# A change to a kernel

A Trainium2 kernel in raw Bass. Each change is traced through the code before it is run; then its result is given, and at the end why.

## The inputs

From the reference program:

~~~python
D_MODEL = 2048
BATCH = 1
SEQ = 256
DEPTH = 2
N_A_LAYERS = max(DEPTH // 2, 1)
N_B_LAYERS = DEPTH - N_A_LAYERS
SSM_EXPAND = 2
D_INNER = SSM_EXPAND * D_MODEL
SSM_HEAD_DIM = 64
SSM_HEADS = D_INNER // SSM_HEAD_DIM
SSM_GROUPS = 8
D_STATE = 128
D_CONV = 4
CHUNK = 128
GN = SSM_GROUPS * D_STATE
CONV_DIM = D_INNER + 2 * GN
D_IN_PROJ = D_INNER + CONV_DIM + SSM_HEADS
ATT_HEAD_DIM = 64
ATT_HEADS = D_MODEL // ATT_HEAD_DIM
KV_HEADS = 4
Q_PER_KV = ATT_HEADS // KV_HEADS
Q_WIDTH = ATT_HEADS * ATT_HEAD_DIM
KV_WIDTH = KV_HEADS * ATT_HEAD_DIM
WINDOW = 128
ROT_DIM = ATT_HEAD_DIM // 4
ROPE_THETA = 500000.0
ALPHA = (2.0 * DEPTH) ** 0.25
BETA = (8.0 * DEPTH) ** -0.25
EPS = 1e-5
DEPTH_2 = 1
N_MIXERS = 2
GRID_W = 64
NA_HEADS = 16
NA_HEAD_DIM = D_MODEL // NA_HEADS
WIN_H = 8
WIN_W = 16
ML_PROJ_FACTOR = 2
ML_INNER = ML_PROJ_FACTOR * D_MODEL
ML_HEADS = 4
ML_HEAD_DIM = ML_INNER // ML_HEADS
ML_QKV_BLOCK = 4
ML_CONV_K = 4
ML_CHUNK = 64
MLP_HIDDEN = 4 * D_MODEL
def setup_inputs(seed=0):
    out = dict(first_inputs(seed))
    for name, value in second_inputs(seed + 1).items():
        if name != "x":
            out[name + "_2"] = value
    return out
def setup_inputs(seed=0):
    import zlib
    import numpy as np
    out = dict(_drawn_inputs(seed))
    spreads = {}
    factors = {'a_conv_b': 5.252,
     'a_norm_w': 7.383,
     'kv_b': 8.0,
     'b_q_bias': 8.0,
     'b_sinks': 8.0,
     'norm_mix_2': 7.775,
     'norm_mlp_2': 9.415,
     'na_q_gain_2': 8.0,
     'na_k_gain_2': 8.0,
     'na_rel_bias_2': 2.903}
    for name, (base, spread) in spreads.items():
        noise = np.random.default_rng([zlib.crc32(name.encode()), seed]).standard_normal(out[name].shape)
        drawn = base * np.exp(spread * noise) if base else spread * noise
        out[name] = __import__('jax').numpy.asarray(drawn.astype(out[name].dtype))
    for name, factor in factors.items():
        out[name] = (out[name] * factor).astype(out[name].dtype)
    return out
~~~

## The kernel

This version passes the check below. Parts that the changes do not touch are left out, as marked.

~~~python
from contextlib import ExitStack
import numpy as np
import concourse.bass as bass
from concourse import mybir
F32 = mybir.dt.float32
F32R = mybir.dt.float32r
I32 = mybir.dt.int32
ALU = mybir.AluOpType
ACT = mybir.ActivationFunctionType
AX_X = mybir.AxisListType.X
P = 128
T = 256
TT = T // P
D = 2048
KT = D // P
PANEL = 512
LINE = 4 * PANEL
NB = PANEL // P
RING = 4
UPP = KT // 2
ENTRY_AHEAD = 3
NEG = -1e30
INNER = 2 * D
HD = 64
SSM_HEADS = INNER // HD
GROUPS = 8
HPG = SSM_HEADS // GROUPS
PAIRS = HPG // 2
CONV_DIM = INNER + 2 * GROUPS * P
CONV_TILES = CONV_DIM // P
XS_TILES = INNER // P
B_TILE0, C_TILE0 = XS_TILES, XS_TILES + GROUPS
BC_PANELS = 2 * GROUPS * P // PANEL
Z_BANKS = (0, 4)
SUM_AT, SPREAD_AT, NORMED_AT = 4, 7, 7
LAST_NORMED = 9
# ... lines 37 to 42 stand in the diff
AH = D // HD
KVH = 4
QPK = AH // KVH
GATE_UNITS = D // PANEL * UPP
AP = AH // 2
# ... lines 48 to 58 left out
ROT = HD // 4
HALF = ROT // 2
ROPE_THETA = 500000.0
SWA_SCALE = HD ** -0.5
NH = 16
ND = D // NH
GW = 64
ROWS = T // GW
WW, WH = 16, 8
NA_SCALE = ND ** -0.5
BW = 2 * WW - 1
PADW = 2 * GW
DIAGS = 2 * ROWS - 1
KEPT_DIAGS = DIAGS - 1
HIDDEN = 4 * D
NV_UNITS = D // PANEL * UPP
NSLOTS = NV_UNITS + UPP
TURN_Q, TURN_K = 3, 5
NH_LATE = 3 * NH // 4
# ... lines 78 to 83 stand in the diff
          ("q", D // PANEL, UPP), ("gate", D // PANEL, UPP), ("wo", D // PANEL, UPP), ("nq", D // PANEL, UPP),
          ("nk", D // PANEL, UPP), ("nv", D // PANEL, UPP), ("no", D // PANEL, UPP),
          ("mlp", QUARTERS * 8, UPP)]
# ... lines 87 to 91 left out
class Steps:
    def __init__(self, sem):
        self.sem, self.n, self.dyn = sem, 0, 0
    def done(self, ins):
        ins.then_inc(self.sem, 1)
        self.n += 1
        return self.n + self.dyn
    def wait(self, eng, value):
        eng.wait_ge(self.sem, value)
    def enter(self, i, per):
        self.saved = (self.n, self.dyn, per)
        self.dyn = self.dyn + i * per
    def leave(self, times):
        n, dyn, per = self.saved
        assert self.n - n == per, (self.n - n, per)
        self.n, self.dyn = n + per * times, dyn
SMALL = 14
def program(nc, xT, x, pos, conv_w, conv_b, dt_bias, a_log, d_skip, norm_w, w_in, w_out, kv_w, kv_b, b_in,
# ... lines 110 to 112 left out
    with es:
        sems = {}
        def S(name):
            if name not in sems:
                sems[name] = es.enter_context(nc.semaphore(name))
            return sems[name]
        cursor = [16512]
        def place(name, shape, dt=F32, at=None):
            size = 4 * int(np.prod(shape[1:]))
            size = (size + 31) // 32 * 32
            if at is None:
                at = cursor[0]
                cursor[0] += size
            assert at + size <= 229344, (name, at, size)
            return nc.alloc_sbuf_tensor_at(name, list(shape), dt, offset=at)
# ... lines 128 to 132 left out
        g2col = place("g2col", [P, KT])
        b2col = place("b2col", [P, KT])
        padrow = place("padrow", [DIAGS * NH, PADW])
        align(LINE)
# ... lines 137 to 144 stand in the diff
        bcol = place("bcol", [P, 2, KT])
        rcol = place("rcol", [P, 2, KT])
# ... lines 147 to 151 left out
        posi = place("posi", [P, TT], I32)
        cs = place("cs", [P, 2, TT, HALF])
# ... lines 154 to 157 left out
        halfpi = place("halfpi", [P, 1])
        ssq = place("ssq", [P, TT])
        rsq = place("rsq", [P, TT])
# ... lines 161 to 164 left out
        xtok = place("xtok", [P, TT, D])
        R = cursor[0]
        cursor[0] = xtok_at
        xc = place("xc", [P, 2, 2, PANEL])
        zs = place("zs", [P, NB, T])
        CBs = place("CBs", [P, 2, 3 * P])
        assert cursor[0] <= R
        cursor[0] = R
        xbc = place("xbc", [P, CONV_TILES, T])
        yl = place("yl", [P, XS_TILES, T], F32R, at=R)
# ... lines 175 to 180 stand in the diff
        ms2 = place("ms2", [P, TT])
        rs2 = place("rs2", [P, TT])
# ... lines 183 to 194 left out
        wdt = place("wdt", [P, KT, SSM_HEADS], at=a0)
        wdr = place("wdr", [P, KT, 2 * SSM_HEADS], F32R, at=a0 + 4096)
# ... lines 197 to 203 stand in the diff
        gT = place("gT", [P, KT, T])
        kvt = place("kvt", [P, TT, PANEL])
        kd = place("kd", [P, TT, KVH, 2, HD])
        oT = place("oT", [P, KT, T])
# ... lines 208 to 216 left out
        xtmp = place("xtmp", [P, 2, 2, T])
        mx, nm, skd, rs, esk, rden = (place(name, [P, AP, TT, 2]) for name in ("mx", "nm", "skd", "rs", "esk", "rden"))
        assert cursor[0] <= 229344, cursor[0]
        cursor[0] = R
        nqt = place("nqt", [P, TT, D])
        nkt = place("nkt", [P, TT, D])
        bias = place("bias", [P, NH, KEPT_DIAGS * GW])
# ... lines 224 to 238 left out
        oraw = [place(f"oraw{n}", [P, 2, T], at=R + 16384 + 8192 + 2048 * n if n < 4 else nsq_at + 2048 * (n - 4))
                for n in range(NH_LATE // 2)]
        cursor[0] = R + 16384 + 32768
        ah = place("ah", [P, KT, T], F32R)
        al = place("al", [P, KT, T], F32R)
        rl = place("rl", [P, 2, NB, T])
        sq = place("sq", [P, NB, T])
        assert cursor[0] <= 229344, cursor[0]
        ps = es.enter_context(nc.psum_tensor("ps", [P, 8, PANEL], F32))
        bias_dram = nc.dram_tensor("bias_scratch", [DIAGS * NH, GW, PADW], F32, kind="Internal").ap()
        cum_dram = nc.dram_tensor("cum_scratch", [SSM_HEADS, T], F32, kind="Internal").ap()
        def tile(t, n, k=1):
            if isinstance(n, int):
                v = t[:, n:n + k, :]
            else:
                v = t[:, bass.ds(n, k), :]
            return v.rearrange("p a b -> p (a b)")
        def cols(t, n, w):
            return t[:, n:n + w] if isinstance(n, int) else t[:, bass.ds(n, w)]
# ... lines 258 to 261 left out
        def split_hi(act, u, dyn):
            act.wait_ge(S(f"landed{u % RING}"), 16 * (u // RING + 1) + dyn * (16 * 8 // RING))
            if u >= RING:
                act.wait_ge(S("unit_done"), u + 1 - RING + dyn * 8)
            act.activation(whi[:, u % RING], raw[:, u % RING], ACT.Copy).then_inc(S("hi_ready"), 1)
        def split_lo(dve, u, dyn):
            dve.wait_ge(S("hi_ready"), u + 1 + dyn * 8)
            dve.tensor_tensor(wlo[:, u % RING], raw[:, u % RING], whi[:, u % RING].bitcast(F32),
                              ALU.subtract).then_inc(S("lo_ready"), 1)
        def feature_unit(pe, u, dyn, c, bank, ah, al):
            pe.wait_ge(S("lo_ready"), u + 1 + dyn * 8)
            for t in range(2):
                k = 2 * c + t
                for n in range(NB):
                    o = ps[:, bank + n // 2, (n % 2) * T:(n % 2 + 1) * T]
                    w_h = whi[:, u % RING, t, n * P:(n + 1) * P]
                    w_l = wlo[:, u % RING, t, n * P:(n + 1) * P]
# ... lines 279 to 284 stand in the diff
            for t in range(2):
                k = 2 * c + t
                for m in range(TT):
                    o = ps[:, bank + m, :]
                    x_h = ah[:, k, m * P:(m + 1) * P]
                    x_l = al[:, k, m * P:(m + 1) * P]
                    pe.matmul(o, x_h, whi[:, u % RING, t, :], start=(k == 0), stop=False)
                    pe.matmul(o, x_h, wlo[:, u % RING, t, :], start=False, stop=False)
                    last = pe.matmul(o, x_l, whi[:, u % RING, t, :], start=False, stop=(k == kts - 1))
            last.then_inc(S("unit_done"), 1)
        def token_tail(pe, u, c, bank, ah, al, kts):
            pe.wait_ge(S("lo_ready"), u + 2)
# ... lines 297 to 310 left out
        XBC, Z, OUT, KV, Q, GATE = (UNIT0[n] for n in ("xbc", "z", "out", "kv", "q", "gate"))
        WO, NQ, NK, NV, NO, MLP = (UNIT0[n] for n in ("wo", "nq", "nk", "nv", "no", "mlp"))
        END = UNITS
        L_KV, L_Q, L_GATE, L_WO, L_NQ, L_NK, L_NV, L_NO, L_MLP = 0, 1, 5, 9, 13, 17, 21, 25, 29
        ACC_BASE = (CONV_DIM // PANEL // 2 + 2, CONV_DIM // PANEL // 2 + 2)
        def rows2(w):
            return w.rearrange("(u t p) n -> u p t n", t=2, p=P)
        def wait(eng, name, value):
            if not isinstance(value, int) or value > 0:
                eng.wait_ge(S(name), value)
        block = es.enter_context(nc.Block())
        @block.sync
        def _(sp):
# ... lines 324 to 365 left out
            with sp.Fori(0, QUARTERS) as q:
# ... lines 367 to 369 left out
                with sp.Fori(0, 4) as i:
                    for c in range(UPP):
                        rows = w2[bass.ds(q * D + c * 2 * P, 2 * P), bass.ds(i * PANEL, PANEL)]
# ... lines 373 to 379 left out
        def _(pool):
# ... lines 381 to 412 left out
            pool.affine_select(out=e2[:], in_=e2[:], compare_op=ALU.is_ge, fill=0.0, base=HD - 1,
                               pattern=[[-1, P]], channel_multiplier=HD).then_inc(S("const_ready"), 1)
# ... lines 415 to 422 stand in the diff
                                   zs[:, 2:4, :].rearrange("p a b -> p (a b)"), ALU.add).then_inc(S("sq_half"), 1)
                pool.wait_ge(S("sq_half"), i + 1)
                pool.tensor_tensor(zs[:, 0, :], zs[:, 0, :], zs[:, 1, :], ALU.add).then_inc(S("sq_summed"), 1)
# ... lines 426 to 431 left out
            pool.wait_ge(S("ms_read"), GROUPS)
            for m in range(TT):
                pool.dma_start(xtok[:, m, :], x[m * P:(m + 1) * P, :]).then_inc(S("xtok_in"), 16)
# ... lines 435 to 454 left out
                    pool.tensor_tensor(rsq[:], rsq[:], rsq[:], ALU.mult).then_inc(S("rsq_ready"), 1)
# ... lines 456 to 459 left out
            def norm_rows(layer, first, every, sem):
                for n in range(NORM_PIECES):
                    pool.wait_ge(S("unit_done"), first + every * n)
                    at = n // 2 * PANEL
                    src = (ln_g, ln_b)[n % 2]
                    pool.dma_start(lnrow[:, n % 2, at:at + PANEL],
                                   src[layer:layer + 1, at:at + PANEL].to_broadcast([P, PANEL])).then_inc(S(f"{sem}{n // 2}"), 16)
            for n in range(D // PANEL):
                pool.wait_ge(S("unit_done"), KV + 4 + 2 * n)
                src = q_bias[n * PANEL:(n + 1) * PANEL].rearrange("(a n) -> a n", a=1)
# ... lines 470 to 474 left out
            def neighbour_bias(half, n):
                src = bass.AP(bias_dram.tensor, (n + 1 - half) * NH * GW * PADW + GW - 1,
# ... lines 477 to 479 left out
            def columns_kept(half, first):
                pool.wait_ge(S("nrs_ready" if half else "rx_ready"), 1)
                pool.wait_ge(S(f"bias_in{half}"), 16 * KEPT_DIAGS)
                for n in range(NH // HEADS_KEPT):
                    v = bias[half * GW:(half + 1) * GW, n * HEADS_KEPT:(n + 1) * HEADS_KEPT]\
                        .rearrange("p h (i c) -> p (h i) c", c=GW)
                    rows = HEADS_KEPT * KEPT_DIAGS
                    pool.wait_ge(S("unit_done"), first + 2 * n)
                    lo = v[:, :, 0:GW - WW]
                    a = g.done(pool.affine_select(out=lo, in_=lo, compare_op=ALU.is_ge, fill=NEG, base=WW // 2,
                                                  pattern=[[0, rows], [1, GW - WW]], channel_multiplier=-1))
                    pool.wait_ge(S("unit_done"), first + 2 * n + 1)
                    g.wait(pool, a)
                    hi = v[:, :, WW:]
                    g.done(pool.affine_select(out=hi, in_=hi, compare_op=ALU.is_ge, fill=NEG, base=WW // 2 - 1 - WW,
# ... lines 495 to 501 stand in the diff
            ln_rstd(1)
            for n in range(KEPT_DIAGS):
                pool.wait_ge(S("unit_done"), NQ + UPP + 2 * n)
# ... lines 505 to 520 left out
        def _(act):
# ... lines 522 to 556 left out
            act.activation(dv["dlo"][:], ps[SSM_HEADS:P, 4, 0:T], ACT.Copy).then_inc(S("dlo_ready"), 1)
# ... lines 558 to 561 left out
            act.activation(dv["nab"][:], dv["nab"][:], ACT.Ln, bias=ones[0:SSM_HEADS]).then_inc(S("ln_ready"), 1)
# ... lines 563 to 573 stand in the diff
                half = p // 2
# ... lines 575 to 578 left out
                for e in range(2):
# ... lines 580 to 582 left out
                    last = act.activation(Dm[:, p % 2, e, T:], row[:, P:T], ACT.Relu, scale=-1.0,
                                          bias=cumc[:, 1, h:h + 1])
# ... lines 585 to 587 left out
                act.activation(v, v, ACT.Exp, scale=-1.0).then_inc(S("exp_done"), 1)
# ... lines 589 to 615 left out
            for c in range(2 * UPP):
                split_hi(act, OUT + RING + c, 0)
                if c == 1:
                    output_hi(GROUPS - 2)
                if c == 2:
# ... lines 621 to 627 stand in the diff
                act.wait_ge(S("xt_mm"), UPP * (prod // 2) + kp + 1)
                wait(act, "x_ready", UPP * prod + kp - 1 if kp > 1 or prod else 0)
                for n in range(2):
                    k = 2 * kp + n
                    last = act.activation(xtmp[:, kp % 2, n, :], ps[:, 4 + kp % 4, n * T:(n + 1) * T], ACT.Identity,
                                          bias=shift[:, k:k + 1], scale=gain[:, k:k + 1])
# ... lines 634 to 648 left out
            def turned(kp):
                act.wait_ge(S("xt_mm"), UPP * 2 + kp + 1)
                for n in range(2):
                    k = 2 * kp + n
                    last = act.activation(xh[:, k, :], ps[:, 4 + kp % 4, n * T:(n + 1) * T], ACT.Copy,
                                          scale=rcol[:, 1, k:k + 1])
# ... lines 655 to 664 left out
            def queries_by_feature(p):
                act.wait_ge(S("q_mm"), p + 1)
                act.activation(qT[:, p % 2, :], ps[:, 6, 0:T], ACT.Copy).then_inc(S("q_turned"), 1)
# ... lines 668 to 674 left out
            def weights_by_key(p, e):
                act.wait_ge(S("pt_ready"), 2 * p + e + 1)
                wait(act, "o_done", p)
                act.activation(PTm[:, e], ps[:, 6, 0:3 * P], ACT.Copy).then_inc(S("pts_ready"), 1)
            def output_kept(p):
                act.wait_ge(S("o_done"), p + 1)
# ... lines 681 to 687 stand in the diff
                    keys_by_feature(0)
# ... lines 689 to 714 left out
            def rows(dst, n, u0, l0):
# ... lines 716 to 736 left out
            def v_rows(n):
# ... lines 738 to 740 left out
                for m in range(TT):
                    last = act.activation(nqt[:, m, n * PANEL:(n + 1) * PANEL], ps[:, 2 * par + m, :], ACT.Copy,
                                          scale=rx[:, m:m + 1])
# ... lines 744 to 757 left out
            def n_out(h):
                act.wait_ge(S("no_mm"), h + 1)
                src = ps[:, 7, (h % 2) * T:(h % 2 + 1) * T]
                if h < NH_LATE:
                    act.activation(oraw[h // 2][:, h % 2, :], src, ACT.Copy).then_inc(S("no_read"), 1)
                else:
# ... lines 764 to 770 stand in the diff
                    v_rows(j // UPP - 1)
                split_hi(act, NV + RING + j, 0)
                if j == NV_UNITS - 1:
                    act.wait_ge(S("unit_done"), NO)
# ... lines 775 to 794 left out
            for c in range(UPP):
                split_hi(act, NO + 3 * UPP + RING + c, 0)
                if 0 < c < UPP - 1:
                    turned(c - 1)
# ... lines 799 to 833 stand in the diff
        @block.tensor
        def _(pe):
            def acc_free(par, k):
                pe.wait_ge(S(f"acc_free{par}"), k + 1)
# ... lines 838 to 842 left out
            pe.wait_ge(S("small_in"), 16 * SMALL)
            pe.matmul(ps[:, 7, 0:XS_TILES], e2[:], d2[:], start=True, stop=True).then_inc(S("dcol_mm"), 1)
            pe.wait_ge(S("wdl_ready"), 1)
            for n, a_ in enumerate((xh, xl)):
                for k in range(KT):
# ... lines 848 to 863 stand in the diff
                pe.wait_ge(S(name + "_ready"), 1)
                for c in range(2):
                    o = (2 * n + c) * SSM_HEADS
# ... lines 867 to 873 stand in the diff
                    pe.wait_ge(S("cb_read"), g)
                o, b, c = ps[:, 2 if g else 7, :], xbc[:, B_TILE0 + g, :], xbc[:, C_TILE0 + g, :]
                pe.matmul(o[:, 0:T], b[:, 0:P], c, start=True, stop=True, skip_group_check=True)
                pe.matmul(o[:, T:3 * P], b[:, P:T], c[:, P:T], start=False, stop=True,
                          skip_group_check=True).then_inc(S("cb_ready"), 1)
            def inputs_turned(g, c):
                pe.wait_ge(S("silu_done"), BC_PANELS + g + 1)
# ... lines 881 to 914 left out
            def group(g):
                y_at = Y_AT if g else FIRST_Y_AT
                for j in range(UPP):
# ... lines 918 to 937 left out
                    if g > 0:
                        if j == SUM_AT:
# ... lines 940 to 945 stand in the diff
                group(g)
            def out_pair(i, first, last=False):
                for par in range(2):
                    acc_free(par, CONV_DIM // PANEL // 2 + i)
                    if first and par == 0:
                        pe.wait_ge(S("z_read"), GROUPS - 1)
                    if first and par == 1:
                        pe.wait_ge(S("y_read"), PAIRS * GROUPS)
# ... lines 954 to 1149 left out
            def x3_turned(kp):
                pe.wait_ge(S("x3_ready"), kp // 2 + 1)
# ... lines 1152 to 1154 left out
            for c in range(UPP):
                token_unit(pe, NO + 3 * UPP + c, 0, c, 2 * par, xh, xl, KT)
                if 0 < c < UPP - 1:
                    x3_turned(c - 1)
# ... lines 1159 to 1178 stand in the diff
            dve.sem_inc(S("acc_free0"), 1)
            dve.sem_inc(S("acc_free1"), 1)
            for c in range(4):
                dve.wait_ge(S("xh_ready"), c + 1)
                dve.tensor_tensor(xl[:, 4 * c:4 * c + 4, :], xin[:, 4 * c:4 * c + 4, :],
                                  xh[:, 4 * c:4 * c + 4, :].bitcast(F32), ALU.subtract).then_inc(S("xl_ready"), 1)
# ... lines 1185 to 1188 left out
            dve.tensor_tensor(wdr[:, :, SSM_HEADS:], wdt[:], wdr[:, :, 0:SSM_HEADS].bitcast(F32),
                              ALU.subtract).then_inc(S("wdl_ready"), 1)
            for c in range(RING, UPP):
                split_lo(dve, RING + c, 0)
            dve.wait_ge(S("dcol_mm"), 1)
# ... lines 1194 to 1205 stand in the diff
                        else:
                            d.wait(dve, st[n])
                            v = xbc[:, bass.ds(t, 1), k:T].rearrange("p a b -> p (a b)")
                            ins = dve.scalar_tensor_tensor(v, src[:, 0:T - k], wk, v, ALU.mult, ALU.add)
                        if k < KCONV - 1:
                            st[n] = d.done(ins)
# ... lines 1212 to 1224 stand in the diff
                if more:
                    for c in range(UPP):
                        split_lo(dve, RING + UPP * (n + 1) + c, dyn)
# ... lines 1228 to 1240 left out
            dve.tensor_tensor_scan(dv["cum"][:], dv["one"][:], dv["da"][:], 0.0, ALU.mult, ALU.add)\
               .then_inc(S("cum_ready"), 1)
            for c in range(UPP):
# ... lines 1244 to 1279 stand in the diff
                    dve.wait_ge(S("m_ready"), PAIRS * (g - 1))
                dve.tensor_tensor(CBs[:, g % 2], ps[:, 2 if g else 7, 0:3 * P], mask01[:], ALU.mult).then_inc(S("cb_read"), 1)
            def inputs_scaled(g, c):
# ... lines 1283 to 1285 left out
                src = ps[:, 6, :].rearrange("p (h d) -> p h d", d=HD)
                scale = dtt[:, c, g * HPG:(g + 1) * HPG].unsqueeze(2).to_broadcast([P, HPG, HD])
# ... lines 1288 to 1352 left out
            def residual(i, m, par):
# ... lines 1354 to 1356 left out
                if m == TT - 1:
                    dve.sem_inc(S(f"acc_free{par}"), 1)
                return d.done(dve.bn_stats(stats[:, m, bass.ds(i, 1), :].rearrange("p a b -> p (a b)"), v))
# ... lines 1360 to 1368 stand in the diff
                        gated_rows(GROUPS - 1)
                    if first and c == 2:
                        output_lo(GROUPS - 2)
# ... lines 1372 to 1381 left out
                dve.wait_ge(S("unit_done"), OUT + 2 * UPP * (par + 1) + i * 4 * UPP)
                for m in range(TT):
                    residual(i * 2 + par, m, par)
            def last_rows(n, end, par):
                for m in range(TT):
                    if m == 0:
                        dve.wait_ge(S("first_rows_done"), n + 1)
                    else:
                        dve.wait_ge(S("unit_done"), end)
# ... lines 1391 to 1397 left out
            def xhat(n, m, at):
                if at == 0:
                    dve.wait_ge(S("rstd_ready"), TT * n + m + 1)
                v = xtok[:, m, at * PANEL:(at + 1) * PANEL]
                last = dve.tensor_scalar(v, v, mv[:, m, 0:1], rstd[:, m:m + 1], ALU.subtract, ALU.mult)
                if m == TT - 1:
# ... lines 1404 to 1414 stand in the diff
                scaled(prod, 0, UPP * n)
                xhat(n, 0, 3)
# ... lines 1417 to 1427 left out
            def turned(kp):
                dve.wait_ge(S("xh_turned"), kp + 1)
# ... lines 1430 to 1513 left out
            def gated(n):
                dve.wait_ge(S("o_read"), 2 * n + 2)
                par = (L_GATE + n // 2) % 2
                dve.wait_ge(S(f"acc_free{par}"), 1 + ACC_BASE[par] + (L_GATE + n // 2) // 2 + 1)
                dve.tensor_tensor(tile(oT, 2 * n, 2), tile(oT, 2 * n, 2), tile(gT, 2 * n, 2), ALU.mult)\
# ... lines 1519 to 1526 stand in the diff
                    query_panel(j // UPP)
# ... lines 1528 to 1621 left out
            def n_out(h):
# ... lines 1623 to 1626 left out
                if h % 2:
                    dve.wait_ge(S("no_read"), h + 1)
# ... lines 1629 to 1636 stand in the diff
                if j == 2:
# ... lines 1638 to 1658 left out
            for n in range(D // PANEL):
# ... lines 1660 to 1665 left out
                dve.wait_ge(S("unit_done"), NO + (n + 1) * UPP)
# ... lines 1667 to 1669 left out
                dve.sem_inc(S(f"acc_free{par}"), 1)
                dve.sem_inc(S("x3_ready"), 1)
            split_lo(dve, MLP + RING - 1, 0)
# ... lines 1673 to 1726 stand in the diff
    a = {name: np.asarray(value) for name, value in inputs.items()}
    copy = np.ascontiguousarray
# ... lines 1729 to 1750 left out
~~~

## The check

Each version is built for the chip and then run in the instruction-level simulator with its race detector on. The run must end, and the outputs must be finite and agree with the reference within bounds. A version can fail by a data race, a semaphore race, a deadlock, NaN or inf, wrong values, a read of memory that it has not written, or a refusal by the build. The simulator fills memory that was never written with NaN and refuses most reads of bytes that still belong to an earlier tile.

## Change 1, to the kernel above

~~~diff
--- before.py
+++ after.py
@@ -37,6 +37,8 @@
 FIRST_Y_AT, Y_AT = (4, 5, 6, 7), (1, 3, 5, 7)
 FIRST_WEIGHTED_AT = (0, 2, 4, 5, 7)
 KCONV = 4
+CONV_PANELS = CONV_DIM // PANEL
+WIDE0, WIDE1 = BC_PANELS, CONV_PANELS - 1
 LN_EPS = 1e-5
 RMS_EPS = 1e-6
 ALPHA = 4.0 ** 0.25
@@ -78,6 +80,7 @@
 KEPT_AT = {NV_UNITS - 1: (0, 1), NV_UNITS: (2, 3), NV_UNITS + 1: (4, 5)}
 VALUES_AT = [UPP * (h // 4 + 1) + 2 * (h % 4) + 1 if h < NH_LATE else NV_UNITS + 1 + h - NH_LATE for h in range(NH)]
 QUARTERS = HIDDEN // D
+SQUARE_AT = 1
 NORM_PIECES = 2 * D // PANEL
 HEADS_KEPT, ROOTS = 4, 4
 PHASES = [("xbc", CONV_DIM // PANEL, UPP), ("z", GROUPS, UPP), ("out", D // PANEL, 2 * UPP), ("kv", 1, UPP),
@@ -137,8 +140,8 @@
         raw = place("raw", [P, RING, 2, PANEL])
         whi = place("whi", [P, RING, 2, PANEL], F32R)
         wlo = place("wlo", [P, RING, 2, PANEL], F32R)
-        xh = place("xh", [P, KT, T], F32R)
-        xl = place("xl", [P, KT, T], F32R)
+        xhl = place("xhl", [P, KT, 2, T], F32R)
+        xh, xl = xhl[:, :, 0, :], xhl[:, :, 1, :]
         mask = place("mask", [P, 3 * P])
         mask01 = place("mask01", [P, 3 * P])
         gcol = place("gcol", [P, 2, KT])
@@ -175,6 +178,7 @@
         yh_at = cursor[0]
         yh = place("yh", [P, XS_TILES, T], F32R)
         xin = place("xin", [P, KT, T], at=yh_at)
+        ang = [place(f"ang{n}", [P, 2, TT, HALF], at=cursor[0] + 128 * n) for n in range(6)]
         Dm = place("Dm", [P, 2, 2, 3 * P])
         Mm = place("Mm", [P, 2, 2, 3 * P])
         cumb = place("cumb", [P, 2, HPG // 2, T])
@@ -197,7 +201,6 @@
         dv = {}
         for n, name in enumerate(["dlo", "v", "nab", "dt", "da", "cum", "one"]):
             dv[name] = place("dt_" + name, [SSM_HEADS, T], at=yh_at + 1024 * n)
-        ang = [place(f"ang{n}", [P, 2, TT, HALF], at=yh_at + 16384 + 4096 + 128 * n) for n in range(6)]
         assert cursor[0] <= 229344
         cursor[0] = R
         qt = place("qt", [P, TT, D])
@@ -279,6 +282,17 @@
                     pe.matmul(o, w_h, ah[:, k, :], start=(k == 0 and n % 2 == 0), stop=False, skip_group_check=True)
                     pe.matmul(o, w_h, al[:, k, :], start=False, stop=False, skip_group_check=True)
                     last = pe.matmul(o, w_l, ah[:, k, :], start=False, stop=(k == KT - 1), skip_group_check=True)
+            last.then_inc(S("unit_done"), 1)
+        def wide_unit(pe, u, dyn, c, bank):
+            pe.wait_ge(S("lo_ready"), u + 1 + dyn * 8)
+            for t in range(2):
+                k = 2 * c + t
+                both = xhl[:, k].rearrange("p a b -> p (a b)")
+                for n in range(NB):
+                    pe.matmul(ps[:, bank + n, :], whi[:, u % RING, t, n * P:(n + 1) * P], both, start=(k == 0), stop=False,
+                              skip_group_check=True)
+                    last = pe.matmul(ps[:, bank + n, 0:T], wlo[:, u % RING, t, n * P:(n + 1) * P], xh[:, k, :], start=False,
+                                     stop=(k == KT - 1), skip_group_check=True)
             last.then_inc(S("unit_done"), 1)
         def token_unit(pe, u, dyn, c, bank, ah, al, kts):
             pe.wait_ge(S("lo_ready"), u + 1 + dyn * 8)
@@ -415,8 +429,11 @@
             pool.wait_ge(S("cum_ready"), 1)
             pool.dma_start(cum_dram, dv["cum"][:]).then_inc(S("cum_out"), 16)
             pool.wait_ge(S("pad_in"), 16 * DIAGS)
-            pool.dma_start(bias_dram, padrow[:].unsqueeze(1).to_broadcast([DIAGS * NH, GW, PADW]))\
-                .then_inc(S("pad_out"), 16)
+            for n in range(DIAGS):
+                pool.wait_ge(S("unit_done"), UPP * (BC_PANELS + n))
+                rows = slice(n * NH, (n + 1) * NH)
+                pool.dma_start(bias_dram[rows], padrow[rows].unsqueeze(1).to_broadcast([NH, GW, PADW]))\
+                    .then_inc(S("pad_out"), 16)
             def group_sums(i):
                 pool.wait_ge(S("sq_ready"), i + 1)
                 pool.tensor_tensor(zs[:, 0:2, :].rearrange("p a b -> p (a b)"), zs[:, 0:2, :].rearrange("p a b -> p (a b)"),
@@ -495,7 +512,7 @@
                                               pattern=[[0, rows], [-1, GW - WW]], channel_multiplier=1))
                 g.wait(pool, g.n)
             pool.wait_ge(S("x_ready"), 2 * UPP)
-            pool.wait_ge(S("pad_out"), 16)
+            pool.wait_ge(S("pad_out"), 16 * DIAGS)
             for n in range(KEPT_DIAGS):
                 pool.wait_ge(S("unit_done"), WO + UPP + 4 * n)
                 neighbour_bias(0, n)
@@ -563,11 +580,13 @@
             silu_panel(2, NB + B_TILE0, UPP - 1)
             with act.Fori(3, BC_PANELS + 1) as i:
                 silu_panel(i, i * NB + (B_TILE0 - NB))
-            act.wait_ge(S("ang_ready"), 1)
-            act.wait_ge(S("halfpi_ready"), 1)
-            act.activation(cs[:, 1], ang[3][:, 1], ACT.Sin)
-            act.activation(cs[:, 0], ang[4][:, 1], ACT.Sin, scale=-1.0, bias=halfpi[:]).then_inc(S("cs_ready"), 1)
-            with act.Fori(BC_PANELS + 1, n) as i:
+            def low_half(n):
+                act.wait_ge(S("unit_done"), UPP * (n + 1))
+                act.wait_ge(S("conv_done"), n)
+                b = 4 - n % 2 * 4
+                act.activation(zs[:], ps[:, b:b + 4, T:2 * T], ACT.Copy).then_inc(S("xbc_low"), 1)
+            for i in range(BC_PANELS + 1, n):
+                low_half(i - 1)
                 silu_panel(i, (i - (BC_PANELS + 1)) * NB)
             silu(n - 1, XS_TILES - NB)
             def decays(p):
@@ -621,7 +640,14 @@
                     group_squares(GROUPS - 1)
                 if c == LAST_NORMED + 1:
                     output_hi(GROUPS - 1)
-            with act.Fori(1, D // PANEL) as i:
+            for c in range(2 * UPP):
+                split_hi(act, OUT + RING + 2 * UPP + c, 0)
+                if c == UPP:
+                    act.wait_ge(S("ang_ready"), 1)
+                    act.wait_ge(S("halfpi_ready"), 1)
+                    act.activation(cs[:, 1], ang[3][:, 1], ACT.Sin)
+                    act.activation(cs[:, 0], ang[4][:, 1], ACT.Sin, scale=-1.0, bias=halfpi[:]).then_inc(S("cs_ready"), 1)
+            with act.Fori(2, D // PANEL) as i:
                 for c in range(2 * UPP):
                     split_hi(act, OUT + RING + c, i * 2)
             def scaled(prod, kp, gain, shift):
@@ -681,7 +707,7 @@
                 act.activation(oT[:, p, :], ps[:, 7, (p % 2) * T:(p % 2 + 1) * T], ACT.Copy).then_inc(S("o_read"), 1)
             def gated_hi(n):
                 act.wait_ge(S("gated"), n + 1)
-                act.activation(tile(xh, 2 * n, 2), tile(oT, 2 * n, 2), ACT.Copy).then_inc(S("og_hi"), 1)
+                act.activation(xh[:, 2 * n:2 * n + 2, :], oT[:, 2 * n:2 * n + 2, :], ACT.Copy).then_inc(S("og_hi"), 1)
             for j in range(ASLOTS):
                 split_hi(act, Q + RING + j, 0)
                 if j == KEYS_AT:
@@ -764,7 +790,7 @@
                     act.activation(xh[:, h, :], src, ACT.Copy).then_inc(S("no_hi"), 1)
             def kept_hi(n):
                 act.wait_ge(S("no_read"), 2 * n + 2)
-                act.activation(tile(xh, 2 * n, 2), oraw[n][:].rearrange("p a b -> p (a b)"), ACT.Copy)\
+                act.activation(xh[:, 2 * n:2 * n + 2, :], oraw[n][:], ACT.Copy)\
                    .then_inc(S("no_hi"), 1)
             for j in range(NSLOTS):
                 if j % UPP == 0 and 0 < j <= NV_UNITS:
@@ -799,35 +825,23 @@
             turned(UPP - 2)
             turned(UPP - 1)
             squares(1)
-            def hidden_panel(q, i, s_):
-                for c in range(UPP):
-                    split_hi(act, MLP + RING + s_ * UPP + c, q * 8 + i * 2)
-                act.wait_ge(S("unit_done"), MLP + (s_ + 1) * UPP + q * (8 * UPP) + i * (2 * UPP))
-                par = (L_MLP + s_) % 2
-                n = q * 4 + i * 2 + s_
-                act.wait_ge(S("a_ready"), n + (-1 + 2))
-                v = rl[:, s_]
-                act.activation(v[:, 0:2, :].rearrange("p a b -> p (a b)"), ps[:, 2 * par, :], ACT.Relu)
-                act.activation(v[:, 2:4, :].rearrange("p a b -> p (a b)"), ps[:, 2 * par + 1, :], ACT.Relu)\
-                   .then_inc(S("relu_done"), 1)
-                act.wait_ge(S("relu_done"), n + 1)
-                act.sem_inc(S(f"acc_free{par}"), 1)
-                act.activation(tile(ah, i * (2 * NB) + s_ * NB, NB), v.rearrange("p a b -> p (a b)"), ACT.Square)\
+            def hidden_low(n, dyn):
+                act.wait_ge(S("unit_done"), MLP + (n + 1) * UPP + dyn * (8 * UPP))
+                b = n % 2 * 4
+                act.activation(rl[:, n % 2], ps[:, b:b + 4, T:2 * T], ACT.Copy).then_inc(S("hidden_low"), 1)
+            def hidden_hi(n, dyn):
+                act.wait_ge(S("sq_ready"), n + 1 + dyn * 4)
+                act.wait_ge(S("a_ready"), n + 2 + dyn * 4)
+                act.activation(tile(ah, n * NB, NB), sq[:].rearrange("p a b -> p (a b)"), ACT.Copy)\
                    .then_inc(S("ah_ready"), 1)
-            def down_splits(u0, dyn, n):
-                for c in range(n):
-                    split_hi(act, u0 + RING + c, dyn)
             def quarter(q, lastq):
-                with act.Fori(0, 2) as i:
-                    for s_ in range(2):
-                        hidden_panel(q, i, s_)
-                if not lastq:
-                    with act.Fori(0, 4) as i:
-                        down_splits(MLP + 4 * UPP, q * 8 + i, UPP)
-                else:
-                    with act.Fori(0, 3) as i:
-                        down_splits(MLP + 4 * UPP, i + q * 8, UPP)
-                    down_splits(MLP + 4 * UPP, q * 8 + 3, UPP - RING)
+                for n in range(8):
+                    for c in range(UPP - RING if lastq and n == 7 else UPP):
+                        split_hi(act, MLP + n * UPP + RING + c, q * 8)
+                        if c == SQUARE_AT and 0 < n <= 4:
+                            hidden_hi(n - 1, q)
+                    if n < 4:
+                        hidden_low(n, q)
             with act.Fori(0, QUARTERS - 1) as q:
                 quarter(q, False)
             quarter(QUARTERS - 1, True)
@@ -848,16 +862,21 @@
                     last = pe.matmul(ps[:, 4, 0:T], wdr[:, k, :], a_[:, k, :], start=(n == 0 and k == 0),
                                      stop=(n == 1 and k == KT - 1))
             last.then_inc(S("dt_mm"), 1)
-            acc_free(1, 0)
-            for c in range(UPP):
-                feature_unit(pe, XBC + UPP + c, 0, c, 2, xh, xl)
-            def conv_pair(i):
-                for par in range(2):
-                    acc_free(par, i)
-                    for c in range(UPP):
-                        feature_unit(pe, XBC + UPP * par + c, i * 2, c, 2 * par, xh, xl)
-            with pe.Fori(1, CONV_DIM // PANEL // 2 - 1) as i:
-                conv_pair(i)
+            def conv_panel(n):
+                acc_free(n % 2, n // 2)
+                for c in range(UPP):
+                    feature_unit(pe, XBC + UPP * n + c, 0, c, 2 * (n % 2), xh, xl)
+            def wide_panel(n):
+                if n == WIDE0:
+                    pe.wait_ge(S("cumc_ready"), 1)
+                elif n == WIDE0 + 1:
+                    acc_free(1, n // 2 - 1 + 1)
+                else:
+                    pe.wait_ge(S("xbc_read"), n - WIDE0 - 1)
+                for c in range(UPP):
+                    wide_unit(pe, XBC + UPP * n + c, 0, c, 4 - n % 2 * 4)
+            conv_panel(1)
+            conv_panel(2)
             pe.wait_ge(S("ident_ready"), 1)
             pe.wait_ge(S("dlo_ready"), 1)
             for n, name in enumerate(("dt", "cum")):
@@ -867,7 +886,11 @@
                     last = pe.transpose(ps[:, 5, o:o + SSM_HEADS], dv[name][:, c * P:(c + 1) * P],
                                         ident[0:SSM_HEADS, 0:SSM_HEADS])
             last.then_inc(S("dtt_mm"), 1)
-            conv_pair(CONV_DIM // PANEL // 2 - 1)
+            conv_panel(3)
+            for n in range(WIDE0, WIDE1):
+                wide_panel(n)
+            pe.wait_ge(S("xbc_read"), WIDE1 - WIDE0 - 1)
+            conv_panel(WIDE1)
             def states(g):
                 pe.wait_ge(S("silu_done"), BC_PANELS)
                 if g > 0:
@@ -940,6 +963,7 @@
                             square_sum(g - 1)
                         if j == SPREAD_AT:
                             spread_rstd(g - 1)
+            acc_free(0, CONV_PANELS // 2)
             states(0)
             inputs_turned(0, 0)
             for g in range(GROUPS):
@@ -1159,20 +1183,17 @@
             x3_turned(UPP - 2)
             x3_turned(UPP - 1)
             with pe.Fori(0, QUARTERS) as q:
-                with pe.Fori(0, 2) as i:
-                    for s_ in range(2):
-                        par = (L_MLP + s_) % 2
-                        acc_free(par, ACC_BASE[par] + (L_MLP + s_) // 2 + q * 4 + i)
-                        for c in range(UPP):
-                            pe.wait_ge(S("x_ready"), UPP * 4 + c + 1)
-                            feature_unit(pe, MLP + s_ * UPP + c, q * 8 + i * 2, c, 2 * par, xh, xl)
-                with pe.Fori(0, 2) as i:
-                    for s_ in range(2):
-                        par = (L_MLP + s_) % 2
-                        acc_free(par, ACC_BASE[par] + (L_MLP + 4 + s_) // 2 + q * 4 + i)
-                        for c in range(UPP):
-                            pe.wait_ge(S("a_ready"), q * 4 + (c // 2 + 1 + 2))
-                            token_unit(pe, MLP + (4 + s_) * UPP + c, q * 8 + i * 2, c, 2 * par, ah, al, KT)
+                for n in range(4):
+                    pe.wait_ge(S("down_read"), q * 4 + 2 * (n % 2) + 2)
+                    pe.wait_ge(S("hidden_read"), q * 4 + n + 1)
+                    for c in range(UPP):
+                        pe.wait_ge(S("x_ready"), UPP * 4 + c + 1)
+                        wide_unit(pe, MLP + n * UPP + c, q * 8, c, n % 2 * 4)
+                for n in range(4):
+                    pe.wait_ge(S("hidden_read"), q * 4 + 3 + n // 2 + 2)
+                    for c in range(UPP):
+                        pe.wait_ge(S("a_ready"), q * 4 + (c // 2 + 1 + 2))
+                        token_unit(pe, MLP + (4 + n) * UPP + c, q * 8, c, 2 * n, ah, al, KT)
         @block.vector
         def _(dve):
             d = Steps(S("dve_step"))
@@ -1194,12 +1215,12 @@
             dve.tensor_copy(dcol[:], ps[:, 7, 0:XS_TILES])
             dve.wait_ge(S("xl_ready"), 4)
             one = d.done(dve.memset(dv["one"][:], 1.0))
-            def conv(i, par, t0):
+            def conv(i, par, t0, wide=False):
                 st = [None] * NB
                 for k in range(KCONV):
                     for n in range(NB):
                         t = t0 + n
-                        src = ps[:, 2 * par + n // 2, (n % 2) * T:(n % 2 + 1) * T]
+                        src = zs[:, n, :] if wide else ps[:, 2 * par + n // 2, (n % 2) * T:(n % 2 + 1) * T]
                         wk = cw[:, bass.ds(t, 1), KCONV - 1 - k:KCONV - k].rearrange("p a b -> p (a b)")
                         if k == 0:
                             ins = dve.tensor_scalar(tile(xbc, t), src, wk, cb[:, bass.ds(t, 1)], ALU.mult, ALU.add)
@@ -1212,13 +1233,15 @@
                 ins.then_inc(S("conv_done"), 1)
                 dve.wait_ge(S("conv_done"), i + 1)
                 dve.sem_inc(S(f"acc_free{par}"), 1)
-            pairs = CONV_DIM // PANEL // 2
-            def conv_pairs(first, n, tile0):
-                with dve.Fori(0, n) as i:
-                    d.enter(i, 2 * NB * (KCONV - 1))
-                    for par in range(2):
-                        conv_panel(2 * first + par, i * 2, par, i * (2 * NB) + (tile0 + par * NB), True)
-                    d.leave(n)
+            def wide_panel(n):
+                dve.wait_ge(S("xbc_low"), n - WIDE0 + 1)
+                b = 4 - n % 2 * 4
+                s = d.done(dve.tensor_tensor(zs[:], ps[:, b:b + 4, 0:T], zs[:], ALU.add))
+                d.wait(dve, s)
+                dve.sem_inc(S("xbc_read"), 1)
+                conv(n, n % 2, (n - WIDE0) * NB, wide=True)
+                for c in range(UPP):
+                    split_lo(dve, RING + UPP * (n + 1) + c, 0)
             def conv_panel(n, dyn, par, t0, more):
                 dve.wait_ge(S("unit_done"), XBC + UPP * (n + 1) + dyn * UPP)
                 conv(dyn + n, par, t0)
@@ -1244,36 +1267,16 @@
                 if c == UPP // 2:
                     conv_panel(1, 0, 1, B_TILE0 + NB, False)
                 split_lo(dve, RING + UPP * 2 + c, 0)
-            conv_pairs(1, BC_PANELS // 2 - 1, B_TILE0 + 2 * NB)
-            pf = ang[0][:, 0, :, 0]
-            dve.wait_ge(S("small_in"), 16 * SMALL)
-            s = d.done(dve.tensor_copy(pf, posi[:]))
-            d.wait(dve, s)
-            th, kk, rr, r1, r2 = ang[1][:, 0], ang[1][:, 1], ang[2][:, 0], ang[2][:, 1], ang[3][:, 1]
-            for n in range(HALF):
-                f = float(np.float32(ROPE_THETA) ** np.float32(-2.0 * n / ROT))
-                s = d.done(dve.tensor_scalar(th[:, :, n], pf, f, None, ALU.mult))
-            d.wait(dve, s)
-            s = d.done(dve.tensor_scalar(kk, th, 1.0 / (2 * np.pi), 1.5 * 2 ** 23, ALU.mult, ALU.add))
-            d.wait(dve, s)
-            s = d.done(dve.tensor_scalar(kk, kk, 1.5 * 2 ** 23, None, ALU.subtract))
-            d.wait(dve, s)
-            c1 = 6.28125
-            c2 = float(np.float32(np.round((2 * np.pi - c1) * 2 ** 21) / 2 ** 21))
-            c3 = 2 * np.pi - c1 - c2
-            for src, c_, dst in ((th, c1, rr), (rr, c2, r1), (r1, c3, r2)):
-                s = d.done(dve.scalar_tensor_tensor(dst, kk, -c_, src, ALU.mult, ALU.add))
-                d.wait(dve, s)
-            dve.scalar_tensor_tensor(ang[4][:, 1], r2, -1.0, r2, ALU.mult, ALU.max).then_inc(S("ang_ready"), 1)
-            conv_pairs(BC_PANELS // 2, GROUPS // 2 - 1, 0)
+            conv_panel(2, 0, 0, B_TILE0 + 2 * NB, True)
             dve.wait_ge(S("dtt_mm"), 1)
             dve.tensor_copy(dtt[:].rearrange("p a b -> p (a b)"), ps[:, 5, 0:2 * SSM_HEADS])
             dve.tensor_copy(cumc[:].rearrange("p a b -> p (a b)"), ps[:, 5, 2 * SSM_HEADS:4 * SSM_HEADS])\
                .then_inc(S("cumc_ready"), 1)
             dve.wait_ge(S("cumc_ready"), 1)
-            for par in range(2):
-                n = BC_PANELS + GROUPS - 2 + par
-                conv_panel(n, 0, par, XS_TILES + (par - 2) * NB, par == 0)
+            conv_panel(3, 0, 1, B_TILE0 + 3 * NB, True)
+            for n in range(WIDE0, WIDE1):
+                wide_panel(n)
+            conv_panel(WIDE1, 0, 1, XS_TILES - NB, False)
             def states_masked(g):
                 dve.wait_ge(S("cb_ready"), g + 1)
                 if g > 1:
@@ -1360,9 +1363,32 @@
             def norm_stats(m):
                 d.wait(dve, d.n)
                 dve.bn_aggr(mv[:, m, :], stats[:, m].rearrange("p a b -> p (a b)")).then_inc(S("mv_ready"), 1)
+            def angles():
+                pf = ang[0][:, 0, :, 0]
+                dve.wait_ge(S("small_in"), 16 * SMALL)
+                s = d.done(dve.tensor_copy(pf, posi[:]))
+                d.wait(dve, s)
+                th, kk, rr, r1, r2 = ang[1][:, 0], ang[1][:, 1], ang[2][:, 0], ang[2][:, 1], ang[3][:, 1]
+                for n in range(HALF):
+                    f = float(np.float32(ROPE_THETA) ** np.float32(-2.0 * n / ROT))
+                    s = d.done(dve.tensor_scalar(th[:, :, n], pf, f, None, ALU.mult))
+                d.wait(dve, s)
+                s = d.done(dve.tensor_scalar(kk, th, 1.0 / (2 * np.pi), 1.5 * 2 ** 23, ALU.mult, ALU.add))
+                d.wait(dve, s)
+                s = d.done(dve.tensor_scalar(kk, kk, 1.5 * 2 ** 23, None, ALU.subtract))
+                d.wait(dve, s)
+                c1 = 6.28125
+                c2 = float(np.float32(np.round((2 * np.pi - c1) * 2 ** 21) / 2 ** 21))
+                c3 = 2 * np.pi - c1 - c2
+                for src, c_, dst in ((th, c1, rr), (rr, c2, r1), (r1, c3, r2)):
+                    s = d.done(dve.scalar_tensor_tensor(dst, kk, -c_, src, ALU.mult, ALU.add))
+                    d.wait(dve, s)
+                dve.scalar_tensor_tensor(ang[4][:, 1], r2, -1.0, r2, ALU.mult, ALU.max).then_inc(S("ang_ready"), 1)
             def out_panel(i, par, first, last=False):
                 for c in range(2 * UPP - 1 if last else 2 * UPP):
                     split_lo(dve, OUT + RING + 2 * UPP * par + c, i * 4)
+                    if (i, par, c) == (0, 1, 2):
+                        angles()
                     if first and c == 0:
                         y_read(PAIRS * GROUPS - 1)
                     if first and c == 1:
@@ -1404,11 +1430,10 @@
                     last.then_inc(S("xhat_ready"), 1)
             def scaled(prod, kp, first):
                 dve.wait_ge(S("xtmp_ready"), first + kp + 1)
-                src = xtmp[:, kp % 2].rearrange("p a b -> p (a b)")
-                s = d.done(dve.tensor_copy(tile(xh, 2 * kp, 2), src))
-                d.wait(dve, s)
-                dve.tensor_tensor(tile(xl, 2 * kp, 2), src, tile(xh, 2 * kp, 2).bitcast(F32), ALU.subtract)\
-                   .then_inc(S("x_ready"), 1)
+                hi, lo = xh[:, 2 * kp:2 * kp + 2, :], xl[:, 2 * kp:2 * kp + 2, :]
+                s = d.done(dve.tensor_copy(hi, xtmp[:, kp % 2]))
+                d.wait(dve, s)
+                dve.tensor_tensor(lo, xtmp[:, kp % 2], hi.bitcast(F32), ALU.subtract).then_inc(S("x_ready"), 1)
             def entry_panel(n, first, prod, rows=None):
                 for m, at in ((0, 0), (0, 1), (1, 0), (1, 1), (0, 2), (1, 2)):
                     xhat(n, m, at)
@@ -1519,8 +1544,8 @@
                    .then_inc(S("gated"), 1)
             def gated_lo(n):
                 dve.wait_ge(S("og_hi"), n + 1)
-                dve.tensor_tensor(tile(xl, 2 * n, 2), tile(oT, 2 * n, 2), tile(xh, 2 * n, 2).bitcast(F32),
-                                  ALU.subtract).then_inc(S("x_ready"), 1)
+                dve.tensor_tensor(xl[:, 2 * n:2 * n + 2, :], oT[:, 2 * n:2 * n + 2, :],
+                                  xh[:, 2 * n:2 * n + 2, :].bitcast(F32), ALU.subtract).then_inc(S("x_ready"), 1)
             for j in range(ASLOTS):
                 split_lo(dve, Q + RING + j, 0)
                 if j < GATE_AT and j % UPP == UPP - 1:
@@ -1629,8 +1654,8 @@
                     dve.sem_inc(S("x_ready"), 1)
             def kept_lo(n):
                 dve.wait_ge(S("no_hi"), n + 1)
-                dve.tensor_tensor(tile(xl, 2 * n, 2), oraw[n][:].rearrange("p a b -> p (a b)"),
-                                  tile(xh, 2 * n, 2).bitcast(F32), ALU.subtract).then_inc(S("x_ready"), 1)
+                dve.tensor_tensor(xl[:, 2 * n:2 * n + 2, :], oraw[n][:], xh[:, 2 * n:2 * n + 2, :].bitcast(F32),
+                                  ALU.subtract).then_inc(S("x_ready"), 1)
             for j in range(NSLOTS):
                 if j == 0:
                     scale_heads(0, nqt)
@@ -1673,54 +1698,47 @@
             turned(UPP - 2)
             turned(UPP - 1)
             dve.sem_inc(S("a_ready"), 2)
-            def hidden_lo(q, i, s_):
-                for c in range(UPP):
-                    split_lo(dve, MLP + RING + s_ * UPP + c, q * 8 + i * 2)
-                n = q * 4 + i * 2 + s_
-                dve.wait_ge(S("relu_done"), n + 1)
-                v = rl[:, s_].rearrange("p a b -> p (a b)")
-                s = d.done(dve.tensor_tensor(sq[:].rearrange("p a b -> p (a b)"), v, v, ALU.mult))
-                dve.wait_ge(S("ah_ready"), n + 1)
-                d.wait(dve, s)
-                k = i * (2 * NB) + s_ * NB
-                dve.tensor_tensor(tile(al, k, NB), sq[:].rearrange("p a b -> p (a b)"), tile(ah, k, NB).bitcast(F32),
-                                  ALU.subtract).then_inc(S("a_ready"), 1)
-            def down(q, i, s_, final=False):
-                par = (L_MLP + s_) % 2
-                n = UPP - RING if final and (i, s_) == (1, 1) else UPP
-                for c in range(n):
-                    split_lo(dve, MLP + (4 + s_) * UPP + RING + c, q * 8 + i * 2)
-                dve.wait_ge(S("unit_done"), MLP + (5 + s_) * UPP + q * (8 * UPP) + i * (2 * UPP))
-                for m in range(TT):
-                    at = i * 2 + s_
-                    v = cols(xtok[:, m, :], at * PANEL, PANEL)
-                    s = d.done(dve.scalar_tensor_tensor(v, ps[:, 2 * par + m, :], rsq[:, m:m + 1], v, ALU.mult, ALU.add))
-                d.wait(dve, s)
-                dve.sem_inc(S("x4_ready" if final else f"acc_free{par}"), 1)
+            dve.sem_inc(S("hidden_read"), 2)
+            dve.sem_inc(S("down_read"), 4)
+            def hidden_sum(n, dyn):
+                dve.wait_ge(S("hidden_low"), n + 1 + dyn * 4)
+                b = n % 2 * 4
+                v = rl[:, n % 2]
+                s = d.done(dve.tensor_tensor(v, ps[:, b:b + 4, 0:T], v, ALU.add))
+                d.wait(dve, s)
+                dve.sem_inc(S("hidden_read"), 1)
+                v = v.rearrange("p a b -> p (a b)")
+                dve.scalar_tensor_tensor(sq[:].rearrange("p a b -> p (a b)"), v, 0.0, v, ALU.max, ALU.mult)\
+                   .then_inc(S("sq_ready"), 1)
+            def hidden_lo(n, dyn):
+                dve.wait_ge(S("ah_ready"), n + 1 + dyn * 4)
+                dve.tensor_tensor(tile(al, n * NB, NB), sq[:].rearrange("p a b -> p (a b)"),
+                                  tile(ah, n * NB, NB).bitcast(F32), ALU.subtract).then_inc(S("a_ready"), 1)
+            def down(n, dyn, final):
+                dve.wait_ge(S("unit_done"), MLP + (5 + n) * UPP + dyn * (8 * UPP))
+                for m in range(TT):
+                    v = xtok[:, m, n * PANEL:(n + 1) * PANEL]
+                    s = d.done(dve.scalar_tensor_tensor(v, ps[:, 2 * n + m, :], rsq[:, m:m + 1], v, ALU.mult, ALU.add))
+                d.wait(dve, s)
+                dve.sem_inc(S("down_read"), 1)
                 if final:
-                    dve.sem_inc(S(f"acc_free{par}"), 1)
-            def up(q):
-                with dve.Fori(0, 2) as i:
-                    d.enter(i, 2)
-                    for s_ in range(2):
-                        hidden_lo(q, i, s_)
-                    d.leave(2)
+                    dve.sem_inc(S("x4_ready"), 1)
+            def quarter(q, final):
+                for n in range(8):
+                    for c in range(UPP - RING if final and n == 7 else UPP):
+                        split_lo(dve, MLP + n * UPP + RING + c, q * 8)
+                        if c == SQUARE_AT + 1 and 0 < n <= 4:
+                            hidden_lo(n - 1, q)
+                    if n < 4:
+                        hidden_sum(n, q)
+                    else:
+                        down(n - 4, q, final)
+            dve.wait_ge(S("rsq_ready"), 1)
             with dve.Fori(0, QUARTERS - 1) as q:
                 d.enter(q, 4 + 4 * TT)
-                saved = d.saved
-                up(q)
-                dve.wait_ge(S("rsq_ready"), 1)
-                with dve.Fori(0, 2) as i:
-                    d.enter(i, 2 * TT)
-                    for s_ in range(2):
-                        down(q, i, s_)
-                    d.leave(2)
-                d.saved = saved
+                quarter(q, False)
                 d.leave(QUARTERS - 1)
-            up(QUARTERS - 1)
-            for i in range(2):
-                for s_ in range(2):
-                    down(QUARTERS - 1, i, s_, final=True)
+            quarter(QUARTERS - 1, True)
 def kernel(**inputs):
     import concourse.bacc as bacc
     from concourse.bass_utils import run_bass_kernel_spmd
~~~

### Trace

1. Hunks in diff order.
- Constants CONV_PANELS = 12, WIDE0 = 4, WIDE1 = 11, SQUARE_AT = 1.
- `xh`, `xl` become interleaved views of `xhl`; `ang` moves from inside `yh` to the start of `Dm`.
- New `wide_unit`, four PSUM banks per panel.
- Pool: the bias scratch store is split into 7 DMAs on `pad_out`.
- ACT: `low_half` (zs, `xbc_low`); the Sin pair moves to out panel 1; `hidden_low`/`hidden_hi` replace `hidden_panel` (rl, sq, ah; semaphores `hidden_low`, `sq_ready`, `a_ready`, `ah_ready`).
- PE: conv panels 4 to 10 go wide in banks 4-7 and 0-3; `acc_free(0, 6)` before `states(0)`; MLP gated by `down_read`, `hidden_read`.
- DVE: `wide_panel`, `angles`, 3-D hi/lo operands, `hidden_sum`, `hidden_lo`, `down`.

2. `wide_unit`: `xhl[:, k]` is 2 x 256 contiguous columns, so 512 moving columns and one full bank. At k = 0 start=True clears bank+n; the `wlo` matmul then adds into columns 0:T, whose bits are set. Low half plus high half gives the three products of `feature_unit`. The 512-column limit and one bank per matmul hold by the Trainium skill's TensorE page. Closed.

3. Is the first wide panel safe in banks 4-7? n = 4 takes bank 4 - 0 = 4 and waits `cumc_ready`. That comes after DVE reads bank 5; the transposes before it need `dlo_ready`, `dt_ready`, `cum_ready`, so bank 4 has been consumed, and the `dcol` copy of bank 7 stands earlier on DVE. n = 5 takes banks 0-3 and waits acc_free1 >= 3: the initial one, panel 1, panel 3. Panel 2 is before panel 3 on DVE. n = 6 waits xbc_read >= 1 (panel 4); n = 10 waits 5 (panel 8). Panel 11 in banks 2-3 waits xbc_read 6 (panel 9) and acc_free1 >= 6 (initial plus 1, 3, 5, 7, 9). `states(0)` waits acc_free0 >= 7 (initial plus 0, 2, 4, 6, 8, 10), so bank 7 is free. Closed.

4. Does the conv pipeline stall? DVE `conv_panel(2)` splits units 28-35, then waits `dtt_mm`, which PE issues before panel 3. `conv_panel(3)` splits 36-43; PE panel 4 needs up to 39. `wide_panel(4)` waits xbc_low 1; `low_half(4)` needs unit_done 40 and conv_done 4, given by conv(3). It splits 44-51 afterwards, while PE panel 5 can start on 40-43. At the end, `wide_panel(10)` splits 92-99 and split 99 needs unit_done 96, which is panel 11's end and needs lo only up to 95. `silu_panel`'s body is left out, but its call indices are unchanged. No cycle shows.

5. zs: ACT overwrites it only after conv_done n, so the previous conv has read it. DVE's sum takes one PSUM input and waits on its own step before conv. Closed.

6. `ang` over `Dm`: `angles()` runs at (0, 1, 2), after `y_read(PAIRS * GROUPS - 1)` in panel 0. All y matmuls are then done, hence Mm and the Dm reads behind it. ACT reads `ang` after `ang_ready`; its 24 splits of lookahead do not matter, since DVE reaches c = 2 with no wait on ACT's c = 8. The callers' `i` is partly left out; nothing printed makes it fail.

7. Pool: 7 DMAs of 16 rows, last wait unit_done 8 * 10 = 80, below 96; reader waits 112. `cum_out` is issued earlier. Closed.

8. Operands `xh[:, a:b, :]` are legal 3-D patterns; the flattened `tile(xh, ...)` forms shown are replaced. Total bytes of `xhl` equal the old pair.

9. MLP PSUM. Initial hidden_read 2, down_read 4. q = 0: n = 2 needs hidden_read 3 (panel 0 summed); down n = 0 needs 5 (panel 2 summed, banks 0-3), n = 2 needs 6 (panel 3, banks 4-7). q = 1: n = 0 needs down_read 6 (banks 0-3 drained), n = 1 needs 8. q = 3 follows the same arithmetic. DVE steps per quarter: 4 sums + 4 * 2 downs = 12 = `4 + 4 * TT`. Closed.

10. MLP SBUF, the `sq` handoff. The writer is DVE: `dve.scalar_tensor_tensor(sq..., ALU.max, ALU.mult).then_inc(S("sq_ready"), 1)`. The reader is ACT: `act.wait_ge(S("sq_ready"), n + 1 + dyn * 4)`, then the copy of `sq` into `ah`. Is `sq_ready` zero at MLP entry? The name is not new: Pool's `group_sums(i)` has `pool.wait_ge(S("sq_ready"), i + 1)`, and `S(name)` returns one semaphore per name. ACT's `group_squares(GROUPS - 1)` stands in the out phase, so groups 0 to 7 raise it to 8 for Pool's waits. No clear is printed. The increment line itself is left out, but Pool could not get past its wait without it.

11. Values: at q = 0 `hidden_hi(0..3)` wait for 1, 2, 3, 4 with the count already 8. At q = 1 they wait for 5 to 8, again below what stands before any DVE increment. At q = 2 and 3 the waits 9 to 16 are met eight increments, two quarters, early. So none of these waits is tied to its `hidden_sum`.

12. Does another edge order the read? On ACT, `hidden_hi(0)` follows `hidden_low(0)` and splits 12 and 13. Split 13 needs unit_done 10, hence lo_ready 10; DVE made those lo splits (up to unit 11) before `hidden_sum(0)`. The other wait, `a_ready >= 2`, is met by DVE's initial `sem_inc(S("a_ready"), 2)`. For n = 1, a_ready 3 proves `hidden_lo(0)`, which also precedes `hidden_sum(1)`. Nothing orders ACT's read of `sq` after DVE's write.

13. Timing: after `hidden_low(0)`, ACT has two 1024-element copies while DVE has a 1024-element PSUM sum and a 1024-element product. The two are close, so the values could even come out right on one schedule; the missing order stays. `rl` reuse also leaned on `sq_ready` (ACT rewriting rl[0] in `hidden_low(2)`), but `hidden_hi(1)`'s a_ready 3 proves `hidden_lo(0)`, after `hidden_sum(0)`, so that one holds.

14. Weighing: conv, angles, bias and PSUM gating close. The reused, never cleared `sq_ready` makes four waits per quarter vacuous or early, leaving ACT's read of `sq` unordered with DVE's write on every schedule. Wrong values or a semaphore complaint are lesser possibilities. The forecast is a data race on `sq`.

Verdict before the run: it fails with a data race (chance of passing: 5 in 100).

### Result

The version failed with a data race.

~~~text
RaceCondition: Single-core race (core 0)
READ(sq_167) without proper synchronization with prior op WRITE(sq_167) which is DVE instruction #1338, but this READ is only synchronized with DVE instructions through #1334.
Prior Instruction I-17723 : DVE TensorScalarPtr out=[dt.float32@sq_167_set:[[1024, 128], [1, 1024]]] in=[dt.float32@rl_166_set:[[2048, 128], [1, 1024]], 0, dt.float32@rl_166_set:[[2048, 128], [1, 1024]]] op0=AluOpType.max reverse0=False op1=AluOpType.mult reverse1=False apply_transpose=False is_tensor_scalar_addr=False is_scalar_tensor_tensor=True is_tensor_tensor_scan=False negate_second_output=False  update:S[sq_ready]++1
Current Instruction I-3930 : ACT Activation wait:S[a_ready]>=R[Activation_tmp_3927] out=[dt.float32r@ah_164_set:[[4096, 128], [1, 1024]]] in=[dt.float32@sq_167_set:[[1024, 128], [1, 1024]], 0, 1, 0] func=ActivationFunctionType.Copy  update:S[ah_ready]++1
~~~

## Trying a fix

Steps 10 to 12 already found this fault. The unsynchronized write is DVE #1338, the product into `sq`, updating `sq_ready`; the read is ACT's copy into `ah`, ordered only through DVE #1334. The repair gives this handoff its own semaphore, `hidden_sq`, starting at zero.

~~~diff
--- before.py
+++ after.py
@@ -831,5 +831,5 @@
                 act.activation(rl[:, n % 2], ps[:, b:b + 4, T:2 * T], ACT.Copy).then_inc(S("hidden_low"), 1)
             def hidden_hi(n, dyn):
-                act.wait_ge(S("sq_ready"), n + 1 + dyn * 4)
+                act.wait_ge(S("hidden_sq"), n + 1 + dyn * 4)
                 act.wait_ge(S("a_ready"), n + 2 + dyn * 4)
                 act.activation(tile(ah, n * NB, NB), sq[:].rearrange("p a b -> p (a b)"), ACT.Copy)\
@@ -1710,5 +1710,5 @@
                 v = v.rearrange("p a b -> p (a b)")
                 dve.scalar_tensor_tensor(sq[:].rearrange("p a b -> p (a b)"), v, 0.0, v, ALU.max, ALU.mult)\
-                   .then_inc(S("sq_ready"), 1)
+                   .then_inc(S("hidden_sq"), 1)
             def hidden_lo(n, dyn):
                 dve.wait_ge(S("ah_ready"), n + 1 + dyn * 4)
~~~

Each `hidden_hi(n)` now waits for the product of its own `hidden_sum(n)`, with counts 1 to 16 from zero. Through `ah_ready`, `hidden_lo` is ordered after that product too. No cycle appears: `hidden_sum(n)` needs only `hidden_low(n)` and earlier splits, all ahead of `hidden_hi(n)` on ACT. One more semaphore is used, while `relu_done` was dropped. The main risk is a later fault in the MLP or the final values that the race hid. Chance of passing: 87 in 100.

The patched version passed the check.

The run confirms that a separate count for the `sq` handoff closes the race; the patched version was not run on a chip. The patch cures the fault and adds only the order that the read of `sq` needs; the remaining `a_ready` wait is already implied by DVE's order. The forecast's "`hidden_sum(n)` needs only `hidden_low(n)` and earlier splits" is false: for n > 0, `hidden_lo(n - 1)` before it also waits for `hidden_hi(n - 1)`, still earlier on ACT.

## Why change 1 failed

The deciding rule, from the code and the message, is that the count a wait asks for must not be reachable before the write it guards, unless another edge orders the two. Before the change ACT squared `rl` itself into `ah`, and only DVE touched `sq` in the MLP, so `sq` needed no handoff. The Trainium skill's architecture page calls unsynchronized access by independent engines a real hazard, so a chip could copy stale `sq`; not run there.

The trace in hindsight. Steps 10 to 12 decided it. Step 10 inferred the eight earlier increments from Pool's wait, as the increment line is left out.

Step 12 is loose in "those lo splits (up to unit 11)": DVE does make all of them before `hidden_sum(0)`, but lo_ready 10 covers only units 0 to 9. The splits of units 10 and 11, the sum and the product make up the four instructions of the message's gap. Step 11 is false in "again below what stands before any DVE increment": waits 5 to 8 meet a count of 8, so the last equals it. Neither changes the finding. Step 6's "24 splits of lookahead" is false: `split_hi` of unit u waits until unit u - 4 is done, which needs that unit's lo split, so ACT is at most four splits ahead of DVE; the step's conclusion stands.

Step 13's doubt whether values might come out right stays open, since the checker stopped at the race. The patched version's pass settles, for the simulator, the conv, angle, bias and bank checks, including step 6, which leaned on left-out callers.

To carry over. When a change adds a cross-engine handoff, search the whole program for its semaphore's name: a name already counted in an earlier phase and never cleared makes waits that start from 1 pass early.
